# A change to a kernel

A Trainium2 kernel in Tile. Each change is traced through the code before it is run; then its result is given, and at the end why.

## The inputs

From the reference program:

~~~python
D_MODEL = 1024
BATCH = 1
SEQ = 1024
DEPTH = 1
CHUNK = 64
HEAD_DIM = 64
EPS = 1e-6
ROPE_THETA = 10000.0
A_HEADS = 4
A_LEFT_CHUNKS = 8
A_BAND = (A_LEFT_CHUNKS + 1) * CHUNK
REL_CLIP = 128
B_HEADS = 4
IDX_HEADS = 4
IDX_DIM = 64
TOPK_MAX = 256
Q_BLOCK = 128
C_WIDTH = 512
C_BLOCKS = 8
C_BLOCK_DIM = C_WIDTH // C_BLOCKS
C_CONV = 4
LRU_C = 8.0
N_BRANCH = 3
A_WIDTH = A_HEADS * HEAD_DIM
B_WIDTH = B_HEADS * HEAD_DIM
MIX_WIDTH = A_WIDTH + B_WIDTH + C_WIDTH
D_FF = -(-8 * D_MODEL // (3 * 256)) * 256
IN_SPLITS = (A_WIDTH, A_WIDTH, A_WIDTH,
             B_WIDTH, B_WIDTH, B_WIDTH,
             IDX_HEADS * IDX_DIM, IDX_DIM, IDX_HEADS,
             C_WIDTH, C_WIDTH,
             N_BRANCH * D_MODEL)
D_IN = sum(IN_SPLITS)
kernel_name = "hybrid_chunk_attn_dsa_rglru_gated"
~~~

The reference program's inputs, by name, type and shape:

~~~text
x: float32 [1, 1024, 1024]
g_mix: float32 [1, 1024]
w_in: float32 [1, 1024, 5956]
qk_gain_a: float32 [1, 2, 64]
rel_bias: float32 [1, 4, 257]
qk_gain_b: float32 [1, 2, 64]
g_idx_k: float32 [1, 64]
conv_w: float32 [1, 4, 512]
conv_b: float32 [1, 512]
lru_wa: float32 [1, 8, 64, 64]
lru_ba: float32 [1, 512]
lru_wx: float32 [1, 8, 64, 64]
lru_bx: float32 [1, 512]
lru_lambda: float32 [1, 512]
b_gate: float32 [1, 3072]
w_branch: float32 [1, 1024, 1024]
w_out: float32 [1, 1024, 1024]
g_ffn: float32 [1, 1024]
w_ffn_in: float32 [1, 1024, 5632]
w_ffn_out: float32 [1, 2816, 1024]
~~~

## The kernel

This version passes the check below. Parts that the changes do not touch are left out, as marked.

~~~python
from contextlib import ExitStack
import numpy as np
import concourse.bass as bass
import concourse.tile as tile
from concourse import mybir
from concourse._compat import with_exitstack
from concourse.masks import make_identity
F32 = mybir.dt.float32
F32R = mybir.dt.float32r
I32 = mybir.dt.int32
BF16 = mybir.dt.bfloat16
AF = mybir.ActivationFunctionType
OP = mybir.AluOpType
AX = mybir.AxisListType
PSUM = bass.MemoryType.PSUM
T = 1024
D = 1024
NT = 8
KD = 8
DFF = 2816
NF = DFF // 128
EPS = 1e-6
BIG = 1.0e30
TOPK = 256
W0AT = 1
BATCH = ((0, 2), (2, 2), (4, 4))
AHEAD = 2
NSLOT = 50
NRING = 7
NPAIR = 6
TILES = ((6, 3, 2, 4), (7, 5, 4))
ON_POOL = ('12', '21')
NPS = 0
YL = 3
ORDER = ("KAAGKKKAKKAKAKKKKKKAGGGAKKKKAYAKGGAGAKKKKKKKAKKKAZ"
         "AAAKKGKGZKKKKBCBGBCBCBCBBBZBBFBFBGGBBBBTTWFFWWFFWWW")
COL_AQ, COL_AK, COL_AV = 0, 256, 512
COL_BQ, COL_BK, COL_BV = 768, 1024, 1280
COL_IDX = 1536
COL_CX, COL_CY, COL_GT = 1860, 2372, 2884
SMALL = [("g_mix", 8), ("g_ffn", 8), ("conv_w", 16), ("conv_b", 4), ("bax", 8), ("lam", 4),
# ... lines 42 to 46 left out
NSMALL = _o
class Slots:
    of = {}
    def __init__(self, pool, slots):
        self.pool = pool
        self.free_list = list(slots)
        n = len(self.free_list)
        self.low = n
        self.n = 0
    def get(self, shape=(128, 1024), dtype=F32, name="w"):
        i = self.free_list.pop(0)
        self.low = min(self.low, len(self.free_list))
        self.n += 1
        t = self.pool.tile(list(shape), dtype, name=f"{name}_{self.n}", tag=f"s{i}", padded_shape=None)
        self.of[id(t)] = (i, t)
        return t
    def free(self, *tiles):
        for t in tiles:
            i, _ = self.of.pop(id(t))
            self.free_list.append(i)
@with_exitstack
def hybrid_kernel(ctx: ExitStack, tc: tile.TileContext, x, small, cs, bias_a, lru_w, w_idx, w_zg, w_c, w_g, w_b,
                  w_o, w_fi, w_fo, out):
    nc = tc.nc
    V, S, G, PE = nc.vector, nc.scalar, nc.gpsimd, nc.tensor
    const = ctx.enter_context(tc.tile_pool(name="const", bufs=1))
    arena = ctx.enter_context(tc.tile_pool(name="arena", bufs=1))
    dram = ctx.enter_context(tc.tile_pool(name="dram", bufs=1, space=bass.MemoryType.DRAM))
    sl = Slots(arena, range(NRING, NSLOT))
    ring = Slots(arena, range(NRING))
    ident = const.tile([128, 128], F32, name="ident")
    make_identity(nc, ident)
    sm = const.tile([128, NSMALL], F32, name="sm")
    nc.sync.dma_start(sm, small)
    y_dram = [dram.tile([128, T], F32, name=f"yd{n}") for n in range(8)]
    def smc(name, j=0, n=1):
        o, _ = SMALL_OFF[name]
        return sm[:, o + j:o + j + n]
    def split(raw, hi, lo, eng=None):
        S.activation(hi, raw, AF.Copy)
        (eng or V).tensor_tensor(lo, raw, hi.bitcast(F32), op=OP.subtract)
    def load_split(src, shape, name, sl=None, pin=False):
        sl = ring if sl is None else sl
        raw = sl.get(shape, F32, name + "r")
        ins = nc.sync.dma_start(raw, src)
        if pin:
            tc.keep_in_program_order(ins)
        hi = sl.get(shape, F32R, name + "h")
        lo = sl.get(shape, F32R, name + "l")
        split(raw, hi, lo)
        sl.free(raw)
        return hi, lo
    def mm3(o, lh, ll, rh, rl, first, last, **kw):
        PE.matmul(o, lhsT=lh, rhs=rh, start=first, stop=False, **kw)
        PE.matmul(o, lhsT=lh, rhs=rl, start=False, stop=False, **kw)
        PE.matmul(o, lhsT=ll, rhs=rh, start=False, stop=last, **kw)
    def rsqrt(dst, src, n, scale, eng=None):
        E = G if eng is None else eng
        v = const.tile([128, n], F32, name="rs_v", tag=f"rsv{n}", bufs=2)
        y = const.tile([128, n], F32, name="rs_y", tag=f"rsy{n}", bufs=2)
        t = const.tile([128, n], F32, name="rs_t", tag=f"rst{n}", bufs=2)
        E.tensor_scalar(v, src, scale, EPS, op0=OP.mult, op1=OP.add)
# ... lines 109 to 118 left out
    ps = tc.tile_pool(name="ps", bufs=1, space=PSUM)
    psum = ps.__enter__()
    def gbank(shape=(128, 512)):
        return psum.tile(list(shape), F32, name="G", tag="G", bufs=2)
    def sbank(shape=(128, 1024)):
        return psum.tile(list(shape), F32, name="S", tag="S", bufs=2)
    def tbank(shape=(128, 512)):
        return psum.tile(list(shape), F32, name="T", tag="T", bufs=2)
    ss_x = const.tile([128, NT], F32, name="ss_x")
    rs_x = const.tile([128, NT], F32, name="rs_x")
# ... lines 129 to 131 left out
    def load_w0():
        for k0, kn in W0K:
            raw = ring.get((128, kn, 324), F32, "w0r")
            nc.sync.dma_start(raw, w_idx[:, k0:k0 + kn, :])
            w0r.append(raw)
    def split_w0():
        for (k0, kn), raw in zip(W0K, w0r):
            hi, lo = ring.get((128, kn, 324), F32R, "w0h"), ring.get((128, kn, 324), F32R, "w0l")
            split(raw, hi, lo)
            ring.free(raw)
            w0.append((k0, kn, hi, lo))
    xts = []
    for t in range(NT):
        xt = sl.get((128, D), F32, "x")
# ... lines 146 to 173 left out
    def bc(ap, n):
        a = list(ap.ap)
        return bass.AP(tensor=ap.tensor, offset=ap.offset, ap=[a[0], *a[1:-1], [0, n], a[-1]])
    LO, HI = slice(0, 64), slice(64, 128)
    def stack(p, e, o, scale=None):
        for dst, own, other in ((e, LO, HI), (o, HI, LO)):
            if scale is None:
                S.activation(dst[own], p[own], AF.Copy)
                V.tensor_sub(dst[other], p[own], dst[own].bitcast(F32))
            else:
                S.activation(dst[own], p[own], AF.Copy, scale=scale[own])
                V.scalar_tensor_tensor(dst[other], p[own], scale[own], dst[own].bitcast(F32), op0=OP.mult,
                                       op1=OP.subtract)
    def both(p, kh, kl, scale=None):
        for e, own in enumerate((LO, HI)):
            for half in (LO, HI):
# ... lines 190 to 199 left out
    def dots(sb, q, kh, kl, k0, w):
        o = 128 if w == 640 else 0
        segs = [(0, min(512 - o, max(w, 256)))]
        if w > 512 - o:
            segs.append((512 - o, w))
        for c0, c1 in segs:
            PE.matmul(sb[:, o + c0:o + c1], lhsT=q, rhs=kh[:, k0 + c0:k0 + c1], start=True, stop=False)
            PE.matmul(sb[:, o + c0:o + c1], lhsT=q, rhs=kl[:, k0 + c0:k0 + c1], start=False, stop=True)
        return sb[:, o:o + w]
    iw = const.tile([128, NT, 4], F32, name="iw")
    qi = [sl.get((128, T), F32R, "qi") for _ in range(4)]
    kih, kil = sl.get((128, T), F32R, "kih"), sl.get((128, T), F32R, "kil")
    for g in range(2):
# ... lines 213 to 230 left out
        ssk = const.tile([128, 4], F32, name="ssk", bufs=2)
        V.tensor_reduce(ssk, sq, axis=AX.X, op=OP.add)
        rsk = const.tile([128, 4], F32, name="rsk", bufs=2)
# ... lines 234 to 255 left out
        pt = tbank((128, 4, 128))
# ... lines 257 to 279 left out
    def z_group(gi):
        ws = [load_split(w_zg[gi, kk], (128, 4, 256), "wz") for kk in range(2)]
        return ws
    def z_mm(ws, p, t):
        for k in range(KD):
            hh, hl = hT[k]
            wh, wl = ws[k // 4]
            mm3(p, hh[:, 128 * t:128 * t + 128], hl[:, 128 * t:128 * t + 128], wh[:, k % 4], wl[:, k % 4],
                k == 0, k == KD - 1)
    def z_batch(ws, g, name):
        z = sl.get((128, 4, 4, 64), F32, name)
        for a in range(2):
            p = gbank((128, 2, 256))
            for j in range(2):
                z_mm(ws, p[:, j], 4 * g + 2 * a + j)
            S.activation(z[:, 2 * a:2 * a + 2].rearrange("p t h d -> p (t h d)"), p.rearrange("p t c -> p (t c)"),
                         AF.Copy)
        return z
    def head_rstd(z):
        sq = sl.get((128, 16, 64), F32, "sq")
        S.activation(sq, z.rearrange("p t h d -> p (t h) d"), AF.Square)
        s16 = const.tile([128, 16], F32, name="s16", bufs=2)
        V.tensor_reduce(s16, sq, axis=AX.X, op=OP.add)
        r16 = const.tile([128, 16], F32, name="r16", bufs=2)
        rsqrt(r16, s16, 16, 1.0 / 64)
        sl.free(sq)
        V.tensor_mul(z.rearrange("p t h d -> p (t h) d"), z.rearrange("p t h d -> p (t h) d"),
                     r16[:, :, None].to_broadcast([128, 16, 64]))
# ... lines 308 to 322 left out
    def done(ws):
        for wh, wl in ws:
            ring.free(wh, wl)
    ga8 = const.tile([128, 1], F32, name="ga8")
    V.tensor_scalar(ga8, smc("ga", 0), 0.125, None, op0=OP.mult)
    def qk_A(gi):
        ws = z_group(gi)
        r = []
        for g in range(2):
            z = z_batch(ws, g, "zA")
            head_rstd(z)
            r.append(z)
        done(ws)
        return r
    def v_group(gi):
        ws = z_group(gi)
        r = [z_batch(ws, g, "v") for g in range(2)]
        done(ws)
        return r
    zA = [qk_A(0)]
    vA = v_group(2)
    def steps_zA():
        zA.append(qk_A(1))
        yield
    def attention(i, b0, pr, qk, v, mask, yT, isB=False):
# ... lines 348 to 350 left out
        PT = []
        for e in range(2):
            h = 2 * pr + e
            sb = dots(sbank(), q[e][:, 128 * i:128 * i + 128], kh[e], kl[e], 128 * b0, w)
            P = sl.get((128, 1024), F32, "P")
            nm = const.tile([128, 1], F32, name="nm", bufs=4)
            V.tensor_tensor_reduce(P[:, 0:w], sb, mask(h), -1.0, 3.0e38, op0=OP.add,
                                   op1=OP.min, accum_out=nm)
            sm_ = const.tile([128, 1], F32, name="sum", bufs=4)
            S.activation(P[:, 0:w], P[:, 0:w], AF.Exp, bias=nm, scale=-1.0, accum_out=sm_)
            rc = const.tile([128, 1], F32, name="rc", bufs=4)
# ... lines 362 to 380 left out
    def steps_A():
        for pr in range(2):
# ... lines 383 to 389 left out
            for i in range(NT):
# ... lines 391 to 401 left out
                yield
    def softplus_neg(dst, lam, n):
        w = sl.get((128, T), F32, "sp_w")
        z, az, kf, f, e, t, u, ki = (w[:, n * q:n * q + n] for q in range(8))
# ... lines 406 to 408 left out
        V.tensor_scalar(az, az, 87.0, None, op0=OP.min)
        V.tensor_scalar(ki, az, 1.4426950408889634, None, op0=OP.mult)
# ... lines 411 to 421 left out
        V.tensor_scalar(t, e, 2.0, None, op0=OP.add)
# ... lines 423 to 430 left out
        V.tensor_scalar(z, z, 0.0, None, op0=OP.max)
        V.scalar_tensor_tensor(dst, e, 2.0, z, op0=OP.mult, op1=OP.add)
        sl.free(w)
    sp = const.tile([128, 4], F32, name="sp")
    softplus_neg(sp, smc("lam", 0, 4), 4)
    sp2 = const.tile([128, 4], F32, name="sp2")
    V.tensor_scalar(sp2, sp, 2.0, None, op0=OP.mult)
    spm4 = const.tile([128, 4], F32, name="spm4")
    V.tensor_scalar(spm4, sp, -4.0, None, op0=OP.mult)
    hb = const.tile([128, 32], F32, name="hb")
    V.tensor_scalar(hb[:, 0:8], smc("bax", 0, 8), 0.5, None, op0=OP.mult)
    V.tensor_scalar(hb[:, 8:32], smc("b_gate", 0, 24), 0.5, None, op0=OP.mult)
    def load_split_col(src, name):
        return load_split(src, (128, KD, 128), name)
    def z_col(w, half):
        p = gbank()
        for k in range(KD):
            hh, hl = hT[k]
            mm3(p, w[0][:, k], w[1][:, k], hh[:, 512 * half:512 * half + 512], hl[:, 512 * half:512 * half + 512],
                k == 0, k == KD - 1)
        return p
# ... lines 452 to 502 left out
    gq8 = const.tile([128, 64], F32, name="gq8")
    G.tensor_scalar(gq8, smc("gb", 0, 64), 0.125, None, op0=OP.mult)
    gk = smc("gb", 64, 64)
    def bm(ap, n):
        return ap[:, None, :].to_broadcast([128, n, ap.shape[-1]])
# ... lines 508 to 544 left out
    nbig = const.tile([128, 1], F32, name="nbig")
    V.memset(nbig, -BIG)
    junk_v = const.tile([128, T], mybir.dt.uint8, name="junk_v")
    junk_s = const.tile([128, T], mybir.dt.int8, name="junk_s")
    class Chain:
        def __init__(self, eng, tl, n):
            self.eng, self.every = eng, tl
            self.tiles = {}
# ... lines 553 to 563 left out
        def take(self, n):
            self.tl, self.n = self.every[:n], n
            for name, t in self.tiles.items():
                setattr(self, name, t[:, 0:n])
        def col(self, name, dt):
            if name not in self.tiles:
                self.tiles[name] = const.tile([128, len(self.every)], dt, name=name + self.eng)
            return self.tiles[name][:, 0:len(self.tl) if hasattr(self, "tl") else None]
        def count_v(self, ap, op, keep=False, keys=None, junk=None):
            outs = []
            for j, i in enumerate(self.tl):
                o = sl.get((128, T), F32, "cj") if keep else junk if keys else junk_v
                V.tensor_scalar(o[:, 0:(i + 1) * 128], (keys or score)[i], ap[:, j:j + 1], 0.0, op0=op, op1=OP.add,
                                accum_out=self.cnt[:, j:j + 1])
                outs.append(o)
            return outs
# ... lines 580 to 631 left out
        slots = [sl.get((128, 2 * T), BF16, "key") for _ in range(2)]
        keys, at = {}, [0, 0]
# ... lines 634 to 661 left out
    m2 = const.tile([128, 384], BF16, name="m2")
    m01 = const.tile([128, 256], BF16, name="m01")
# ... lines 664 to 681 left out
    g_dram = [dram.tile([128, T], F32, name=f"gd{n}") for n in range(24)]
    gates = list(range(24))
    def gate_bias(n):
        return hb[:, 8 + 8 * (n % 3) + n // 3:9 + 8 * (n % 3) + n // 3]
    def steps_G():
        while len(gates) > NPAIR * 2:
            n = gates.pop(0)
            w = load_split_col(w_g[n], "wg")
            gt = ring.get((128, T), F32, "gate")
            for hf in range(2):
                p = z_col(w, hf)
                S.activation(gt[:, 512 * hf:512 * hf + 512], p, AF.Tanh, scale=0.5, bias=gate_bias(n))
            nc.gpsimd.dma_start(g_dram[n], gt)
            ring.free(gt, *w)
            yield
    tq = {}
    def steps_T():
        tmp = Slots(arena, sl.free_list[:4])
        sl.free_list = sl.free_list[4:]
        for kp in range(2):
# ... lines 702 to 704 left out
            for nm, k0, half in (("12", 0, 1), ("11", 0, 0), ("22", 4, 1), ("21", 4, 0)):
                q[nm] = tmp.get((128, 2, 512), F32, "tq")
                for i in range(2):
                    hi, lo = (a[:, 512 * half:512 * half + 512].bitcast(F32) for a in hT[k0 + 2 * kp + i])
                    E = (G if nm in ON_POOL else V)
                    E.tensor_tensor(q[nm][:, i], hi, lo, op=OP.add)
            V.tensor_sub(q["11"], q["12"], q["11"])
            (G if "T3" in ON_POOL else V).tensor_tensor(q["12"], q["22"], q["12"], op=OP.subtract)
            V.tensor_sub(q["22"], q["22"], q["11"])
            (G if "T4" in ON_POOL else V).tensor_tensor(q["21"], q["21"], q["22"], op=OP.subtract)
# ... lines 715 to 719 left out
        sl.free_list = []
        p1_from[0] = ring
        yield
    nb_ = [0]
    def mbank():
        nb_[0] += 1
        return (gbank, tbank, sbank)[nb_[0] // 2 % 3]()[:, 0:512]
    p1, p1_from = {}, [sl]
    def quarter(name, k):
        if name in ("11", "21"):
            return (a[:, 0:512] for a in hT[k + 4 * (name == "21")])
        if name == "22":
            return (a[:, 512:1024] for a in hT[k + 4])
        return (a[:, k % 2] for a in tq[name, k // 2])
    def g_prod(w, i, name, bank_=None):
        p = (bank_ or mbank)()
        for k in range(4):
            mm3(p, w[0][:, i, k], w[1][:, i, k], *quarter(name, k), k == 0, k == 3)
        return p
    def split_g(raw, n, pool, eng=None):
        if n == 1:
            t = pool.get((128, 2, 4, 128), F32R, "gw")
            split(raw, t[:, 0:1], t[:, 1:2], eng)
            return t[:, 0:1], t[:, 1:2], t
        hi, lo = pool.get((128, n, 4, 128), F32R, "gwh"), pool.get((128, n, 4, 128), F32R, "gwl")
        split(raw, hi, lo, eng)
        return hi, lo, hi, lo
    def load_g(n, pool):
        a = pool.get((128, 2, 4, 128), F32, "ga")
        nc.sync.dma_start(a.rearrange("p h k c -> p (h k) c"), w_g[n])
        return a
    def gate_out(n, hf, t):
        S.activation(t, t, AF.Tanh, scale=0.5, bias=gate_bias(n))
        nc.gpsimd.dma_start(g_dram[n][:, 512 * hf:512 * hf + 512], t)
# ... lines 754 to 787 left out
            V.tensor_add(x, x, g_prod(w12, 1, "T2"))
            V.tensor_add(u, x, g_prod(w3, 0, "T3"))
# ... lines 790 to 793 left out
            V.tensor_add(u, u, g_prod(w22, 0, "T4"))
# ... lines 795 to 811 left out
    for hi, lo in hT:
        sl.free(hi, lo)
    hl = sl.free_list
    ring.free_list = rl[:4] + hl[:YL] + rl[4:11 - YL]
    sl.free_list = hl[YL:]
# ... lines 817 to 823 left out
    def load_gate(n):
        gt = sl.get((128, T), F32, "gl")
        tc.keep_in_program_order(nc.sync.dma_start(gt, g_dram[n]))
        return gt
# ... lines 828 to 832 left out
    M = [[None, None] for _ in range(4)]
    def load_wo(q):
        w = [sl.get((128, 2, 512), F32, "wo") for _ in range(2)]
        for kp in range(2):
            tc.keep_in_program_order(nc.sync.dma_start(w[kp], w_o[q, :, 2 * kp:2 * kp + 2]))
        return w
    def comb(dst, a, op, b, eng=G):
        for o, x_, y_ in zip(dst, a, b):
            eng.tensor_tensor(o, x_, y_, op=op)
    def o_split(a, w):
        r = []
        for src, pool in ((a, sl), (w, ring)):
            for kp in range(2):
                hi, lo = pool.get((128, 2, 512), F32R, "oh"), pool.get((128, 2, 512), F32R, "ol")
                split(src[kp], hi, lo)
                r.append((hi, lo))
        return r
# ... lines 850 to 879 left out
    for n in range(8):
        sl.free(*yT[n])
    ring.free_list += [sl.free_list.pop(0) for _ in range(1)]
    x2 = []
    for t in range(NT):
        xt = sl.get((128, D), F32, "x2")
        tc.keep_in_program_order(nc.sync.dma_start(xt, x[128 * t:128 * t + 128, :]))
        x2.append(xt)
    x2_dram = [dram.tile([128, D], F32, name=f"x2d{t}") for t in range(NT)]
    hb_ = {}
    ss2 = const.tile([128, NT], F32, name="ss2")
    rs2 = const.tile([128, NT], F32, name="rs2")
    def norm2(g):
        xn = []
        for t in range(4 * g, 4 * g + 4):
            j = sl.get((128, D), F32, "xn")
            S.activation(j, x2[t], AF.Square, accum_out=ss2[:, t:t + 1])
            rsqrt(rs2[:, t:t + 1], ss2[:, t:t + 1], 1, 1.0 / D, V)
            V.tensor_scalar(j, x2[t], rs2[:, t:t + 1], None, op0=OP.mult)
            nc.gpsimd.dma_start(x2_dram[t], x2[t])
            sl.free(x2[t])
            xn.append(j)
        return xn
    def evac2(xn, kp, at=None):
        raw = sl.get((128, 2, 512), F32, "h2r")
        for k in (2 * kp, 2 * kp + 1):
            p = bank((128, 4, 128), None if at is None else (at + k) % 4)
            for j in range(4):
                PE.transpose(p[:, j], xn[j][:, 128 * k:128 * k + 128], ident)
            S.activation(raw[:, k % 2], p.rearrange("p a b -> p (a b)"), AF.Copy, scale=smc("g_ffn", k))
        return raw
    def keep(name, g, raw):
        hb_[name, g] = (sl.get((128, 2, 512), F32R, "hh"), sl.get((128, 2, 512), F32R, "hl"))
        split(raw, *hb_[name, g])
    def trans2_first(xn):
        raws = [evac2(xn, kp, 0) for kp in range(4)]
        sl.free(*xn)
        for g in range(2):
            keep("11", g, raws[g])
            keep("21", g, raws[2 + g])
        return raws
    def trans2_second(xn, raws):
        pairs = [(evac2(xn, g), evac2(xn, 2 + g)) for g in range(2)]
        sl.free(*xn)
        for g in range(2):
            b11, b21 = raws[g], raws[2 + g]
            b12, b22 = pairs[g]
            t2 = sl.get((128, 2, 512), F32, "t2")
            V.tensor_sub(b11, b12, b11)
            G.tensor_tensor(b12, b22, b12, op=OP.subtract)
            V.tensor_sub(t2, b22, b11)
            G.tensor_tensor(b21, b21, t2, op=OP.subtract)
            for name, r in (("T2", t2), ("T3", b12), ("T1", b11), ("22", b22), ("T4", b21)):
                keep(name, g, r)
                sl.free(r)
    b22, b21 = load_wo(3), load_wo(2)
    A12, A21, A22 = ([M[kp + d][h] for kp in range(2)] for h, d in ((1, 2), (0, 0), (0, 2)))
    ss = [sl.get((128, 2, 512), F32, "s") for _ in range(2)]
    def o_prep(n):
        if n == "5":
            comb(ss, A21, OP.add, A22, V)
        elif n == "6":
            comb(ts, b22, OP.subtract, ts)
            comb(ss, ss, OP.subtract, A11, V)
        elif n == "4":
            comb(ts, ts, OP.subtract, b21)
        elif n == "7":
            comb(b12, b22, OP.subtract, b12)
            comb(A21, A11, OP.subtract, A21)
        elif n == "3":
            comb(ss, A12, OP.subtract, ss)
        r = o_split(*{"5": (ss, ts), "6": (ss, ts), "4": (A22, ts), "7": (A21, b12), "2": (A12, b21), "3": (ss, b22)}[n])
        for f in {"4": (A22, ts), "7": (A11, A21, b12), "3": (A12, ss, b21, b22)}.get(n, ()):
            sl.free(*f)
        return r
    adds = {"1": ((1, 0, 1),), "5": ((1, 1, 1), (0, 1, 1)), "6": ((1, 1, 1),), "4": ((0, 0, -1),),
            "7": ((0, 0, 1), (0, 1, 1)), "2": ((1, 0, 1),), "3": ((1, 1, 1),)}
    order = "1564723"
    nxt.append(o_prep("5"))
    ps.__exit__(None, None, None)
    ps = tc.tile_pool(name="ps2", bufs=1, space=PSUM)
    psum = ps.__enter__()
    nb_ = [0]
    def bank(shape=(128, 512), at=None):
        i = nb_[0] % 8 if at is None else at
        nb_[0] += at is None
        return psum.tile(list(shape), F32, name="B", tag=f"B{i}")
    for s_, n in enumerate(order):
        while len(nxt) < min(2 if s_ < 3 else 3, 7 - s_):
            nxt.append(o_prep(order[s_ + len(nxt)]))
        cur = nxt.pop(0)
        if n == "1":
            X = [bank(at=t) for t in range(4)]
# ... lines 973 to 990 left out
    xn = norm2(1)
    early, late = ring.free_list[:4], ring.free_list[4:]
    more = [sl.free_list.pop(0) for _ in range(14 - len(early) - len(late))]
    rw = Slots(arena, early[:2] + late[:6])
    rr = Slots(arena, early[2:] + more + late[6:])
    NH = NF // 2
    seq = [NH * f + kk for kk in range(NH) for f in range(2)]
    fw, al, be = {}, {}, {}
    act = {(NH - 1, h): None for h in range(2)}
    act_dram = [dram.tile([128, 2, 2, 512], F32, name=f"ad{j}") for j in range(NF // 2)]
    def split_w(raw, n):
        hi, lo = rw.get((128, n, 4, 128), F32R, "fwh"), rw.get((128, n, 4, 128), F32R, "fwl")
        split(raw, hi, lo)
        return hi, lo
    def load_a(j):
        a = rr.get((128, 2, 4, 128), F32, "fa")
        nc.sync.dma_start(a.rearrange("p h k c -> p (h k) c"), w_fi[j, 0])
        fw[j] = (a, split_w(a, 2))
    def prod(w, i, name):
        p = bank()
        for k in range(4):
            hi, lo = hb_[name, k // 2]
            mm3(p, w[0][:, i, k], w[1][:, i, k], hi[:, k % 2], lo[:, k % 2], k == 0, k == 3)
        return p
    def ffn_first(j):
        load_a(j)
        al[j] = sl.get((128, 2, 512), F32, "al")
        be[j] = sl.get((128, 2, 512), F32, "be")
        w = fw[j][1]
        S.activation(al[j][:, 0], prod(w, 0, "11"), AF.Copy)
        V.tensor_add(be[j][:, 0], al[j][:, 0], prod(w, 1, "21"))
        rw.free(*w)
    def ffn_rest(j):
        a = fw[j][0]
        b = rr.get((128, 2, 4, 128), F32, "fb")
        nc.sync.dma_start(b.rearrange("p h k c -> p (h k) c"), w_fi[j, 1])
        s12 = rr.get((128, 2, 4, 128), F32, "s12")
        s34 = rr.get((128, 2, 4, 128), F32, "s34")
        G.tensor_tensor(s12[:, 0], b[:, 0], b[:, 1], op=OP.add)
        G.tensor_tensor(s12[:, 1], s12[:, 0], a[:, 0], op=OP.subtract)
        G.tensor_tensor(s34[:, 0], a[:, 0], b[:, 0], op=OP.subtract)
        G.tensor_tensor(s34[:, 1], a[:, 1], s12[:, 1], op=OP.subtract)
        w12 = split_w(s12, 2)
        w34 = split_w(s34, 2)
        w22 = split_w(b[:, 1:2], 1)
        rr.free(a, b, s12, s34)
        x, y = al[j], be[j]
        V.tensor_add(x[:, 0], x[:, 0], prod(w12, 1, "T2"))
        V.tensor_add(x[:, 1], x[:, 0], prod(w34, 0, "T3"))
        p5 = prod(w12, 0, "T1")
        V.tensor_add(y[:, 1], x[:, 1], p5)
        V.tensor_add(x[:, 0], x[:, 0], p5)
        V.tensor_add(x[:, 0], x[:, 0], prod(w34, 1, "22"))
        V.tensor_add(x[:, 1], x[:, 1], prod(w22, 0, "T4"))
        rw.free(*w12, *w34, *w22)
        f, kk = j // NH, j % NH
        if kk < NH - 1:
            ga = sl.get((128, 2, 512), F32, "act")
            gv = [ga[:, hf] for hf in range(2)]
        else:
            if f == 0:
                for hf in range(2):
                    act[kk, hf] = sl.get((128, 2, 512), F32, "act")
            gv = [act[kk, hf][:, f] for hf in range(2)]
        for hf, (g_, u_) in enumerate(((y[:, 0], x[:, 1]), (x[:, 0], y[:, 1]))):
            S.activation(gv[hf], g_, AF.Tanh, scale=0.5)
            V.scalar_tensor_tensor(gv[hf], gv[hf], 1.0, g_, op0=OP.add, op1=OP.mult)
            V.tensor_mul(gv[hf], gv[hf], u_)
        sl.free(x, y)
        if kk < NH - 1:
            nc.gpsimd.dma_start(act_dram[kk][:, :, f], ga)
            sl.free(ga)
    for n in range(2):
        ffn_first(seq[n])
    trans2_second(xn, raws2)
    for n in range(NF):
        ffn_rest(seq[n])
        if n + 2 < NF:
            ffn_first(seq[n + 2])
        if n + 3 == NF:
            fore, sl.free_list = sl.free_list, []
            for nm in ("11", "21"):
                for g in range(2):
                    sl.free(*hb_.pop((nm, g)))
            sl.free_list, fore = fore, sl.free_list
    for pair in hb_.values():
        sl.free(*pair)
    ring = Slots(arena, fore + rw.free_list + rr.free_list[:4])
    sl.free_list = rr.free_list[4:] + sl.free_list
    order = [0, 1, NH - 1] + list(range(2, NH - 1))
    def load_act(n, h):
        if n < NH and order[n] != NH - 1:
            kk = order[n]
            act[kk, h] = sl.get((128, 2, 512), F32, "act")
            tc.keep_in_program_order(nc.sync.dma_start(act[kk, h], act_dram[kk][:, h]))
    def load_x(t):
        xt = sl.get((128, D), F32, "xr")
        tc.keep_in_program_order(nc.sync.dma_start(xt, x2_dram[t]))
        xr.append(xt)
    def load_w(kk, q0, q1):
        w = {}
        for q in range(q0, q1, 2):
            n = min(2, q1 - q)
            t = ring.get((128, n, 512), F32, "fo")
            tc.keep_in_program_order(nc.sync.dma_start(t, w_fo[kk, :, q:q + n]))
            for i in range(n):
                w[q + i] = t[:, i]
            w["t", q] = t
        return w
    def free_w(w):
        ring.free(*[t for q, t in w.items() if isinstance(q, tuple)])
    def split_into(src, n):
        hi, lo = ring.get((128, n, 512), F32R, "foh"), ring.get((128, n, 512), F32R, "fol")
        for dst, r in src:
            split(r, hi[:, dst], lo[:, dst])
        return hi, lo
    TT = lambda e, o, a, b, op: e.tensor_tensor(o, a, b, op=op)
    ADD, SUB = OP.add, OP.subtract
    both_ = slice(0, 2)
    xr = []
    def prep1(n, kk):
        if n == 0:
            load_act(0, 0)
        B = load_w(kk, 0, 2)
        load_act(n + 1, 0)
        if n >= 6:
            load_x(n - 6)
        if n >= 8:
            load_act(n - 8, 1)
        w = split_into([(both_, B["t", 0])], 2)
        free_w(B)
        return split_into([(both_, act[kk, 0])], 2), w
    def prep2(n, kk):
        B = load_w(kk, 1, 4)
        load_act(n + 3, 1)
        if n < 3:
            load_x(n + 5)
        ts = ring.get((128, 2, 512), F32, "T12")
        TT(G, ts[:, 0], B[2], B[1], SUB)
        TT(G, ts[:, 1], B[3], ts[:, 0], SUB)
        free_w(B)
        ss = ring.get((128, 2, 512), F32, "S12")
        TT(G, ss[:, 0], act[kk, 1][:, 0], act[kk, 1][:, 1], ADD)
        TT(V, ss[:, 1], ss[:, 0], act[kk, 0][:, 0], SUB)
        w = split_into([(both_, ts)], 2)
        a = split_into([(both_, ss)], 2)
        ring.free(ts, ss)
        return a, w
    def prep3(n, kk):
        B = load_w(kk, 0, 4)
        ts = ring.get((128, 2, 512), F32, "T34")
        TT(G, ts[:, 1], B[2], B[1], SUB)
        TT(V, ts[:, 1], B[3], ts[:, 1], SUB)
        TT(V, ts[:, 1], ts[:, 1], B[0], SUB)
        TT(G, ts[:, 0], B[3], B[2], SUB)
        free_w(B)
        ss = ring.get((128, 512), F32, "S3")
        TT(V, ss, act[kk, 0][:, 0], act[kk, 1][:, 0], SUB)
        w = split_into([(both_, ts)], 2)
        a = split_into([(0, ss), (1, act[kk, 1][:, 1])], 2)
        ring.free(ts, ss)
        return a, w
    def prep4(n, kk):
        B = load_w(kk, 3, 4)
        ss = ring.get((128, 512), F32, "S4")
        TT(G, ss, act[kk, 1][:, 0], act[kk, 1][:, 1], ADD)
        TT(V, ss, ss, act[kk, 0][:, 0], SUB)
        TT(G, ss, act[kk, 0][:, 1], ss, SUB)
        w = split_into([(0, B[3])], 1)
        free_w(B)
        a = split_into([(0, ss)], 1)
        ring.free(ss)
        return a, w
    plan = [
        (prep1, ((0, 0, 1), (1, 1, 0)), ((0, 0, 0, 1), (1, 0, 0, 1))),
        (prep2, ((0, 1, 1), (1, 0, 0)), ((0, 0, 1, 1), (1, 0, 1, 1), (1, 1, 1, 1, G))),
        (prep3, ((0, 0, 0), (1, 1, 1)), ((1, 1, 0, -1), (0, 1, 0, 1), (0, 1, 1, 1, G))),
        (prep4, ((1, 0, 0),), ((1, 0, 1, 1),)),
    ]
    last_of = {(h, c): max(m for m, p in enumerate(plan) if any(q[1:3] == (h, c) for q in p[2]))
               for h in range(2) for c in range(2)}
    steps = [(m, n) for m in range(4) for n in range(NH)]
    ready = []
    def prepare(s):
        if s < len(steps):
            m, n = steps[s]
            ready.append(plan[m][0](n, order[n]))
    for s in range(AHEAD):
        prepare(s)
    banks = [None, None]
    for s, (m, n) in enumerate(steps):
        prepare(s + AHEAD)
        a, w = ready.pop(0)
        prods = plan[m][1]
        for b, i, j in (prods[::-1] if m == 2 and n == NH - 1 else prods):
            on = b == 0 and m > 0
            if n == 0 and not on:
                banks[b] = [bank(at=4 * b + t) for t in range(4)]
            for t in range(4):
                c = slice(128 * t, 128 * t + 128)
                mm3(banks[b][t], a[0][:, i, c], a[1][:, i, c], w[0][:, j], w[1][:, j], n == 0 and not on, n == NH - 1,
                    skip_group_check=True)
        ring.free(*a, *w)
        if n < NH - 1:
            continue
        for b in dict.fromkeys(q[0] for q in plan[m][2]):
            for t in range(4):
                for b_, h, c, sign, *eng in plan[m][2]:
                    if b_ != b:
                        continue
                    cols = slice(512 * c, 512 * c + 512)
                    o = xr[4 * h + t][:, cols]
                    if eng:
                        tmp = ring.get((128, 512), F32, "pt")
                        S.activation(tmp, banks[b][t], AF.Copy, scale=0.5 * sign)
                        G.tensor_tensor(o, o, tmp, op=OP.add)
                        ring.free(tmp)
                    else:
                        V.scalar_tensor_tensor(o, banks[b][t], 0.5 * sign, o, op0=OP.mult, op1=OP.add)
                    if last_of[h, c] == m and not (m == 2 and b == 1):
                        (nc.sync if m == 3 else nc.scalar).dma_start(out[128 * (4 * h + t):128 * (4 * h + t) + 128, cols], o)
    sl.free(*act.values(), *xr)
    ps.__exit__(None, None, None)
_INV = np.array([
# ... lines 1215 to 1219 left out
def _rope_tables():
    ang = np.arange(T, dtype=np.float32)[:, None] * _INV[None, :]
    c = np.cos(ang.astype(np.float64)).astype(np.float32)
    s = np.sin(ang.astype(np.float64)).astype(np.float32)
    tab = np.stack([np.concatenate([c, c], 1), np.concatenate([-s, s], 1)], 1)
    return tab.reshape(NT, 128, 2, 64).transpose(1, 0, 2, 3)
def _layout(i):
    cols = lambda v, n: v.reshape(n, 128).T
    rows = lambda v: np.broadcast_to(v.reshape(1, -1), (128, v.size))
    ga = i["qk_gain_a"][0]
# ... lines 1230 to 1256 left out
    fo = i["w_ffn_out"][0].reshape(2, NF // 2, 128, 2, 512)
    fo = np.stack([fo[1, :, :, 0], fo[0, :, :, 0], fo[0, :, :, 1], fo[1, :, :, 1]], 2)
# ... lines 1259 to 1263 left out
_ARGS = ["x", "small", "cs", "bias_a", "lru_w", "w_idx", "w_zg", "w_c", "w_g", "w_b", "w_o", "w_fi", "w_fo"]
def kernel(**inputs):
# ... lines 1266 to 1270 left out
    for name in _ARGS:
        a = np.ascontiguousarray(laid[name])
        arrays["in_" + name] = a
        args.append(nc.dram_tensor("in_" + name, a.shape, mybir.dt.from_np(a.dtype), kind="ExternalInput").ap())
    args.append(nc.dram_tensor("out_y", (T, D), F32, kind="ExternalOutput").ap())
# ... lines 1276 to 1280 left out
~~~

## The check

Each version is built for the chip and then run in the instruction-level simulator with its race detector on. The run must end, and the outputs must be finite and agree with the reference within bounds. A version can fail by a data race, a semaphore race, a deadlock, NaN or inf, wrong values, a read of memory that it has not written, or a refusal by the build. The simulator fills memory that was never written with NaN and refuses most reads of bytes that still belong to an earlier tile. Tile gives a tile its slot at its first write; tiles of one tag take their slots in the order in which the code first writes them, while other ready work may be reordered; a deadlock over slots is found when the kernel is built.

## Change 1, to the kernel above

~~~diff
--- before.py
+++ after.py
@@ -24,7 +24,7 @@
 TOPK = 256
 W0AT = 1
 BATCH = ((0, 2), (2, 2), (4, 4))
-AHEAD = 2
+AHEAD = 4
 NSLOT = 50
 NRING = 7
 NPAIR = 6
@@ -995,31 +995,42 @@
     rr = Slots(arena, early[2:] + more + late[6:])
     NH = NF // 2
     seq = [NH * f + kk for kk in range(NH) for f in range(2)]
-    fw, al, be = {}, {}, {}
-    act = {(NH - 1, h): None for h in range(2)}
-    act_dram = [dram.tile([128, 2, 2, 512], F32, name=f"ad{j}") for j in range(NF // 2)]
+    fw, gx, xb = {}, {}, {}
+    pair_dram = [[dram.tile([128, 2, 512], F32, name=f"pd{m}_{kk}") for kk in range(NH)] for m in range(3)]
+    s4_dram = [dram.tile([128, 2, 512], F32, name=f"s4d{q}") for q in range((NH + 1) // 2)]
     def split_w(raw, n):
+        if n == 1:
+            t = rw.get((128, 2, 4, 128), F32R, "fw")
+            split(raw, t[:, 0:1], t[:, 1:2])
+            return t[:, 0:1], t[:, 1:2], t
         hi, lo = rw.get((128, n, 4, 128), F32R, "fwh"), rw.get((128, n, 4, 128), F32R, "fwl")
         split(raw, hi, lo)
-        return hi, lo
+        return hi, lo, hi, lo
     def load_a(j):
         a = rr.get((128, 2, 4, 128), F32, "fa")
         nc.sync.dma_start(a.rearrange("p h k c -> p (h k) c"), w_fi[j, 0])
         fw[j] = (a, split_w(a, 2))
-    def prod(w, i, name):
-        p = bank()
+    def prod(w, i, name, p, first=True, last=True):
         for k in range(4):
             hi, lo = hb_[name, k // 2]
-            mm3(p, w[0][:, i, k], w[1][:, i, k], hi[:, k % 2], lo[:, k % 2], k == 0, k == 3)
+            mm3(p, w[0][:, i, k], w[1][:, i, k], hi[:, k % 2], lo[:, k % 2], k == 0 and first, k == 3,
+                skip_group_check=True)
         return p
+    nx_, ny_ = [0], [0]
+    def xbank():
+        nx_[0] += 1
+        return bank(at=nx_[0] % 3)
+    def ybank():
+        ny_[0] += 1
+        return bank(at=3 + ny_[0] % 5)
     def ffn_first(j):
         load_a(j)
-        al[j] = sl.get((128, 2, 512), F32, "al")
-        be[j] = sl.get((128, 2, 512), F32, "be")
+        g = gx[j] = sl.get((128, 2, 512), F32, "gx")
         w = fw[j][1]
-        S.activation(al[j][:, 0], prod(w, 0, "11"), AF.Copy)
-        V.tensor_add(be[j][:, 0], al[j][:, 0], prod(w, 1, "21"))
-        rw.free(*w)
+        xb[j] = prod(w, 0, "11", xbank())
+        S.activation(g[:, 0], xb[j], AF.Copy)
+        V.tensor_add(g[:, 0], g[:, 0], prod(w, 1, "21", ybank()))
+        rw.free(*w[2:])
     def ffn_rest(j):
         a = fw[j][0]
         b = rr.get((128, 2, 4, 128), F32, "fb")
@@ -1034,32 +1045,49 @@
         w34 = split_w(s34, 2)
         w22 = split_w(b[:, 1:2], 1)
         rr.free(a, b, s12, s34)
-        x, y = al[j], be[j]
-        V.tensor_add(x[:, 0], x[:, 0], prod(w12, 1, "T2"))
-        V.tensor_add(x[:, 1], x[:, 0], prod(w34, 0, "T3"))
-        p5 = prod(w12, 0, "T1")
-        V.tensor_add(y[:, 1], x[:, 1], p5)
-        V.tensor_add(x[:, 0], x[:, 0], p5)
-        V.tensor_add(x[:, 0], x[:, 0], prod(w34, 1, "22"))
-        V.tensor_add(x[:, 1], x[:, 1], prod(w22, 0, "T4"))
-        rw.free(*w12, *w34, *w22)
         f, kk = j // NH, j % NH
-        if kk < NH - 1:
-            ga = sl.get((128, 2, 512), F32, "act")
-            gv = [ga[:, hf] for hf in range(2)]
-        else:
-            if f == 0:
-                for hf in range(2):
-                    act[kk, hf] = sl.get((128, 2, 512), F32, "act")
-            gv = [act[kk, hf][:, f] for hf in range(2)]
-        for hf, (g_, u_) in enumerate(((y[:, 0], x[:, 1]), (x[:, 0], y[:, 1]))):
-            S.activation(gv[hf], g_, AF.Tanh, scale=0.5)
-            V.scalar_tensor_tensor(gv[hf], gv[hf], 1.0, g_, op0=OP.add, op1=OP.mult)
-            V.tensor_mul(gv[hf], gv[hf], u_)
-        sl.free(x, y)
-        if kk < NH - 1:
-            nc.gpsimd.dma_start(act_dram[kk][:, :, f], ga)
-            sl.free(ga)
+        if f == 0:
+            act[0], act[1] = (sl.get((128, 2, 512), F32, "act") for _ in range(2))
+        g, x = gx[j], xb[j]
+        a0, a1 = act[0][:, f], act[1][:, f]
+        prod(w12, 1, "T2", x, False)
+        S.activation(g[:, 1], x, AF.Copy)
+        p5 = prod(w12, 0, "T1", ybank())
+        S.activation(a1, p5, AF.Copy)
+        gate(g[:, 0])
+        prod(w34, 0, "T3", x, False)
+        V.tensor_add(a1, a1, x)
+        prod(w34, 1, "22", p5, False)
+        V.tensor_add(g[:, 1], g[:, 1], p5)
+        gate(g[:, 1])
+        prod(w22, 0, "T4", x, False)
+        V.tensor_mul(a0, g[:, 0], x)
+        V.tensor_mul(a1, a1, g[:, 1])
+        for w in (w12, w34, w22):
+            rw.free(*w[2:])
+        sl.free(g)
+        if f == 0:
+            return
+        (a11, a12), (a21, a22) = ((act[h][:, 0], act[h][:, 1]) for h in range(2))
+        s = sl.get((128, 2, 512), F32, "ss")
+        if kk % 2 == 0:
+            act["s4"] = sl.get((128, 2, 512), F32, "s4")
+        s4 = act["s4"]
+        nc.gpsimd.dma_start(pair_dram[0][kk], act[0])
+        V.tensor_add(s[:, 0], a21, a22)
+        V.tensor_sub(s[:, 1], s[:, 0], a11)
+        V.tensor_sub(a21, a11, a21)
+        V.tensor_sub(s4[:, kk % 2], a12, s[:, 1])
+        nc.gpsimd.dma_start(pair_dram[1][kk], s)
+        nc.gpsimd.dma_start(pair_dram[2][kk], act[1])
+        sl.free(act[0], act[1], s)
+        if kk % 2 or kk == NH - 1:
+            n = kk % 2 + 1
+            nc.gpsimd.dma_start(s4_dram[kk // 2][:, 0:n], s4[:, 0:n])
+            sl.free(s4)
+    act = {}
+    def gate(t):
+        S.activation(t, t, AF.Silu)
     for n in range(2):
         ffn_first(seq[n])
     trans2_second(xn, raws2)
@@ -1075,141 +1103,144 @@
             sl.free_list, fore = fore, sl.free_list
     for pair in hb_.values():
         sl.free(*pair)
-    ring = Slots(arena, fore + rw.free_list + rr.free_list[:4])
-    sl.free_list = rr.free_list[4:] + sl.free_list
-    order = [0, 1, NH - 1] + list(range(2, NH - 1))
-    def load_act(n, h):
-        if n < NH and order[n] != NH - 1:
-            kk = order[n]
-            act[kk, h] = sl.get((128, 2, 512), F32, "act")
-            tc.keep_in_program_order(nc.sync.dma_start(act[kk, h], act_dram[kk][:, h]))
+    ring = Slots(arena, fore + rw.free_list + rr.free_list + sl.free_list[:9])
+    sl.free_list = sl.free_list[9:]
+    def load(t, src):
+        tc.keep_in_program_order(nc.sync.dma_start(t, src))
+        return t
+    def split_pair(raw, n=2):
+        if n == 1:
+            t = ring.get((128, 2, 512), F32R, "fo")
+            split(raw, t[:, 0:1], t[:, 1:2])
+            return t[:, 0:1], t[:, 1:2], t
+        hi, lo = ring.get((128, 2, 512), F32R, "foh"), ring.get((128, 2, 512), F32R, "fol")
+        split(raw, hi, lo)
+        return hi, lo, hi, lo
+    xr, b34 = [], {}
     def load_x(t):
-        xt = sl.get((128, D), F32, "xr")
-        tc.keep_in_program_order(nc.sync.dma_start(xt, x2_dram[t]))
-        xr.append(xt)
-    def load_w(kk, q0, q1):
-        w = {}
-        for q in range(q0, q1, 2):
-            n = min(2, q1 - q)
-            t = ring.get((128, n, 512), F32, "fo")
-            tc.keep_in_program_order(nc.sync.dma_start(t, w_fo[kk, :, q:q + n]))
-            for i in range(n):
-                w[q + i] = t[:, i]
-            w["t", q] = t
-        return w
-    def free_w(w):
-        ring.free(*[t for q, t in w.items() if isinstance(q, tuple)])
-    def split_into(src, n):
-        hi, lo = ring.get((128, n, 512), F32R, "foh"), ring.get((128, n, 512), F32R, "fol")
-        for dst, r in src:
-            split(r, hi[:, dst], lo[:, dst])
-        return hi, lo
-    TT = lambda e, o, a, b, op: e.tensor_tensor(o, a, b, op=op)
-    ADD, SUB = OP.add, OP.subtract
-    both_ = slice(0, 2)
-    xr = []
-    def prep1(n, kk):
-        if n == 0:
-            load_act(0, 0)
-        B = load_w(kk, 0, 2)
-        load_act(n + 1, 0)
-        if n >= 6:
-            load_x(n - 6)
-        if n >= 8:
-            load_act(n - 8, 1)
-        w = split_into([(both_, B["t", 0])], 2)
-        free_w(B)
-        return split_into([(both_, act[kk, 0])], 2), w
-    def prep2(n, kk):
-        B = load_w(kk, 1, 4)
-        load_act(n + 3, 1)
-        if n < 3:
-            load_x(n + 5)
+        xr.append(load(sl.get((128, D), F32, "xr"), x2_dram[t]))
+    def split_act(m, kk):
+        raw = load(ring.get((128, 2, 512), F32, "fa"), pair_dram[m][kk])
+        a = split_pair(raw)
+        ring.free(raw)
+        return a
+    def weights(kk, q):
+        return load(ring.get((128, 2, 512), F32, "fw"), w_fo[kk, :, q:q + 2])
+    def prep1(kk):
+        B = weights(kk, 0)
+        a = split_act(0, kk)
+        if kk > 2:
+            load_x(kk - 3)
+        w = split_pair(B)
+        ring.free(B)
+        return a, w
+    def prep2(kk):
+        B = ring.get((128, 512), F32, "fw")
+        load(B, w_fo[kk, :, 1])
+        b34[kk] = load(sl.get((128, 2, 512), F32, "fw2"), w_fo[kk, :, 2:4])
+        a = split_act(1, kk)
         ts = ring.get((128, 2, 512), F32, "T12")
-        TT(G, ts[:, 0], B[2], B[1], SUB)
-        TT(G, ts[:, 1], B[3], ts[:, 0], SUB)
-        free_w(B)
-        ss = ring.get((128, 2, 512), F32, "S12")
-        TT(G, ss[:, 0], act[kk, 1][:, 0], act[kk, 1][:, 1], ADD)
-        TT(V, ss[:, 1], ss[:, 0], act[kk, 0][:, 0], SUB)
-        w = split_into([(both_, ts)], 2)
-        a = split_into([(both_, ss)], 2)
-        ring.free(ts, ss)
+        V.tensor_sub(ts[:, 0], b34[kk][:, 0], B)
+        V.tensor_sub(ts[:, 1], b34[kk][:, 1], ts[:, 0])
+        w = split_pair(ts)
+        ring.free(ts, B)
         return a, w
-    def prep3(n, kk):
-        B = load_w(kk, 0, 4)
+    def prep3(kk):
+        B = weights(kk, 0)
+        a = split_act(2, kk)
         ts = ring.get((128, 2, 512), F32, "T34")
-        TT(G, ts[:, 1], B[2], B[1], SUB)
-        TT(V, ts[:, 1], B[3], ts[:, 1], SUB)
-        TT(V, ts[:, 1], ts[:, 1], B[0], SUB)
-        TT(G, ts[:, 0], B[3], B[2], SUB)
-        free_w(B)
-        ss = ring.get((128, 512), F32, "S3")
-        TT(V, ss, act[kk, 0][:, 0], act[kk, 1][:, 0], SUB)
-        w = split_into([(both_, ts)], 2)
-        a = split_into([(0, ss), (1, act[kk, 1][:, 1])], 2)
-        ring.free(ts, ss)
+        V.tensor_sub(ts[:, 0], b34[kk][:, 1], b34[kk][:, 0])
+        V.tensor_add(ts[:, 1], ts[:, 0], B[:, 1])
+        V.tensor_sub(ts[:, 1], ts[:, 1], B[:, 0])
+        w = split_pair(ts)
+        ring.free(ts, B)
         return a, w
-    def prep4(n, kk):
-        B = load_w(kk, 3, 4)
-        ss = ring.get((128, 512), F32, "S4")
-        TT(G, ss, act[kk, 1][:, 0], act[kk, 1][:, 1], ADD)
-        TT(V, ss, ss, act[kk, 0][:, 0], SUB)
-        TT(G, ss, act[kk, 0][:, 1], ss, SUB)
-        w = split_into([(0, B[3])], 1)
-        free_w(B)
-        a = split_into([(0, ss)], 1)
-        ring.free(ss)
+    def prep4(kk):
+        if kk % 2 == 0:
+            s4[0] = load(ring.get((128, 2, 512), F32, "fa"), s4_dram[kk // 2])
+        a = split_pair(s4[0][:, kk % 2:kk % 2 + 1], 1)
+        if kk % 2 or kk == NH - 1:
+            ring.free(s4[0])
+        w = split_pair(b34[kk][:, 1:2], 1)
+        sl.free(b34[kk])
         return a, w
+    s4 = [None]
     plan = [
-        (prep1, ((0, 0, 1), (1, 1, 0)), ((0, 0, 0, 1), (1, 0, 0, 1))),
-        (prep2, ((0, 1, 1), (1, 0, 0)), ((0, 0, 1, 1), (1, 0, 1, 1), (1, 1, 1, 1, G))),
-        (prep3, ((0, 0, 0), (1, 1, 1)), ((1, 1, 0, -1), (0, 1, 0, 1), (0, 1, 1, 1, G))),
-        (prep4, ((1, 0, 0),), ((1, 0, 1, 1),)),
+        (prep1, ((0, 0, 1), (1, 1, 0))),
+        (prep2, ((0, 1, 1), (1, 0, 0))),
+        (prep3, ((0, 0, 0), (1, 1, 1))),
+        (prep4, ((1, 0, 0),)),
     ]
-    last_of = {(h, c): max(m for m, p in enumerate(plan) if any(q[1:3] == (h, c) for q in p[2]))
-               for h in range(2) for c in range(2)}
-    steps = [(m, n) for m in range(4) for n in range(NH)]
+    steps = [(m, kk) for m in range(4) for kk in range(NH)]
     ready = []
     def prepare(s):
         if s < len(steps):
-            m, n = steps[s]
-            ready.append(plan[m][0](n, order[n]))
+            m, kk = steps[s]
+            ready.append(plan[m][0](kk))
+    def quad(h, t, c):
+        return xr[4 * h + t][:, 512 * c:512 * c + 512]
+    def add_bank(p, h, t, c, sign=1.0):
+        o = quad(h, t, c)
+        V.scalar_tensor_tensor(o, p, sign, o, op0=OP.mult, op1=OP.add)
+    def store(h, t, c, eng):
+        r = 128 * (4 * h + t)
+        eng.dma_start(out[r:r + 128, 512 * c:512 * c + 512], quad(h, t, c))
+    def after(m, b, t, p):
+        if m == 0:
+            add_bank(p, 0, t, 0)
+            if b == 1:
+                store(0, t, 0, nc.scalar)
+        elif m == 1 and b == 0:
+            add_bank(p, 0, t, 1)
+        elif m == 1:
+            tmp = ring.get((128, 512), F32, "pt")
+            S.activation(tmp, p, AF.Copy)
+            for h in range(2):
+                V.tensor_add(quad(h, t, 1), quad(h, t, 1), tmp)
+            ring.free(tmp)
+        elif m == 2 and b == 1:
+            add_bank(p, 1, t, 0, -1.0)
+        elif m == 2:
+            add_bank(p, 1, t, 0)
+            store(1, t, 0, nc.scalar)
+            add_bank(p, 1, t, 1)
+            store(1, t, 1, nc.scalar)
+        else:
+            add_bank(p, 0, t, 1)
+            store(0, t, 1, nc.sync)
+    def products(ops, m, kk, b, i, j, t):
+        a, w = ops
+        c = slice(128 * t, 128 * t + 128)
+        mm3(banks[b][t], a[0][:, i, c], a[1][:, i, c], w[0][:, j], w[1][:, j], kk == 0 and (b == 1 or m == 0),
+            kk == NH - 1, skip_group_check=True)
     for s in range(AHEAD):
         prepare(s)
     banks = [None, None]
-    for s, (m, n) in enumerate(steps):
+    LATE = 4
+    for s, (m, kk) in enumerate(steps):
         prepare(s + AHEAD)
-        a, w = ready.pop(0)
+        if m == 3 and kk > NH - LATE:
+            continue
         prods = plan[m][1]
-        for b, i, j in (prods[::-1] if m == 2 and n == NH - 1 else prods):
-            on = b == 0 and m > 0
-            if n == 0 and not on:
+        for b, i, j in (prods[::-1] if m == 2 and kk == NH - 1 else prods):
+            if kk == 0 and (b == 1 or m == 0):
                 banks[b] = [bank(at=4 * b + t) for t in range(4)]
+            if m == 3 and kk == NH - LATE:
+                for t in range(4):
+                    for n in range(LATE):
+                        if n >= len(ready):
+                            prepare(s + AHEAD + 1 + n - len(ready))
+                        products(ready[n], m, kk + n, b, i, j, t)
+                    after(m, b, t, banks[b][t])
+                continue
             for t in range(4):
-                c = slice(128 * t, 128 * t + 128)
-                mm3(banks[b][t], a[0][:, i, c], a[1][:, i, c], w[0][:, j], w[1][:, j], n == 0 and not on, n == NH - 1,
-                    skip_group_check=True)
-        ring.free(*a, *w)
-        if n < NH - 1:
-            continue
-        for b in dict.fromkeys(q[0] for q in plan[m][2]):
-            for t in range(4):
-                for b_, h, c, sign, *eng in plan[m][2]:
-                    if b_ != b:
-                        continue
-                    cols = slice(512 * c, 512 * c + 512)
-                    o = xr[4 * h + t][:, cols]
-                    if eng:
-                        tmp = ring.get((128, 512), F32, "pt")
-                        S.activation(tmp, banks[b][t], AF.Copy, scale=0.5 * sign)
-                        G.tensor_tensor(o, o, tmp, op=OP.add)
-                        ring.free(tmp)
-                    else:
-                        V.scalar_tensor_tensor(o, banks[b][t], 0.5 * sign, o, op0=OP.mult, op1=OP.add)
-                    if last_of[h, c] == m and not (m == 2 and b == 1):
-                        (nc.sync if m == 3 else nc.scalar).dma_start(out[128 * (4 * h + t):128 * (4 * h + t) + 128, cols], o)
-    sl.free(*act.values(), *xr)
+                products(ready[0], m, kk, b, i, j, t)
+            if kk == NH - 1:
+                for t in range(4):
+                    after(m, b, t, banks[b][t])
+        for a, w in (ready if m == 3 and kk == NH - LATE else [ready.pop(0)]):
+            ring.free(*a[2:], *w[2:])
+    sl.free(*xr)
     ps.__exit__(None, None, None)
 _INV = np.array([
     0x3f800000, 0x3f3ff911, 0x3f0ff59a, 0x3ed7e89b, 0x3ea1e89b, 0x3e72d423, 0x3e361887, 0x3e088d77,
~~~

### Trace

**Step 1. The hunks in order.**
- `AHEAD` goes from 2 to 4.
- `fw, al, be` become `fw, gx, xb`. `act_dram` becomes `pair_dram` (3 by 11) and `s4_dram` (6).
- `split_w` with n == 1 packs hi and lo into one slot and returns the slots from index 2 on.
- `prod` takes a PSUM tile `p` and the flags `first` and `last`. `xbank` rotates tags B0 to B2 and `ybank` B3 to B7.
- `ffn_first` keeps its first product in PSUM as `xb[j]`. `gx[j]` is its only `sl` slot.
- `ffn_rest` accumulates T2, T3 and T4 onto `xb[j]` and "22" onto `p5`. It gates with Silu, forms S1, S2, S3 and S4, and writes them to DRAM.
- The last phase gets new slot lists, new prep functions, no factor 0.5, `after`, and a `LATE` tail.

**Step 2. `split_w` and the `rw`/`rr` slots.** `ffn_rest` takes w12 (2), w34 (2) and w22 (1), so 5. `rw` is `early[:2] + late[:6]`, at most 8. The frees use `w[2:]`, which gives (hi, lo) or the single `t`. In `rr`, two live `a` tiles plus b, s12 and s34 make 5, with `b` freed in the same function. The previous code needed the same 5, and `rw` needed 6. Nothing runs short.

**Step 3. `sl` during the FFN.** `gx` holds at most 2, `act` 2, `s` 1 and `s4` 1, so 6. The old code held `al` and `be` for two columns (4), `act` (2) and `ga`, so 7. The new demand is lower.

**Step 4. PSUM accumulation on `xb[j]`.** `prod(w, 0, "11", xbank())` starts with `first=True`, so its k == 0 matmul clears the bank's bits. The later `prod(w12, 1, "T2", x, False)` has no start and adds where the bits are set, as the Trainium skill's PSUM page states. The `S.activation(g[:, 0], xb[j], AF.Copy)` between them only reads. The arithmetic is P1, then P1+T2, then +T3, then +T4 in one bank. `g[:, 1]` is (P1+T2) + (T1+22), and `a1` is T1 + (P1+T2+T3). The old code had `y[:, 1]` = x1+p5, `x[:, 0]` = P1+T2+p5+22, and `x[:, 1]` = P1+T2+T3+T4. The values agree, provided the bank keeps its tile from `ffn_first(j)` to `ffn_rest(j)`.

**Step 5. Who else takes these bank tags in that interval?** The unchanged order is:

`for n in range(2): ffn_first(seq[n])`
`trans2_second(xn, raws2)`
`for n in range(NF): ffn_rest(seq[n])`

First trip: `nx_[0]` becomes 1, so `xb[seq[0]]` = `xb[0]` sits on B1. Second trip: `nx_[0]` becomes 2, so `xb[seq[1]]` = `xb[11]` sits on B2. The y products take B4 and B5 and are fully read within `ffn_first`.

`trans2_second` then runs `pairs = [(evac2(xn, g), evac2(xn, 2 + g)) for g in range(2)]`. Each `evac2` has `at` None and calls `bank((128, 4, 128), None)` twice, so there are 2·2·2 = 8 calls. With `at is None`, `bank` uses `i = nb_[0] % 8` and increments `nb_[0]`. Whatever value the left-out lines leave in `nb_[0]`, eight consecutive calls visit all of B0 to B7. B1 and B2 are among them.

**Step 6. Can the transposes take B1 before `ffn_rest` finishes with it?** The pool is `tc.tile_pool(name="ps2", bufs=1, space=PSUM)` and the tag is `B{i}`, so B1 has one slot. The transpose tile on B1 is first written, in code order, after `xb[0]`, so it needs the release of `xb[0]`. A tile is released only after all its accessors. Those of `xb[0]` include `prod(w12, 1, "T2", x, False)`, `prod(w34, 0, "T3", x, False)`, `prod(w22, 0, "T4", x, False)` and `V.tensor_mul(a0, g[:, 0], x)` in `ffn_rest(0)`.

**Step 7. What do those accessors need?** `prod(..., "T2", ...)` reads `hb_["T2", 0]` and `hb_["T2", 1]`. These come from `keep(name, g, r)` on `t2`, where `V.tensor_sub(t2, b22, b11)` follows `V.tensor_sub(b11, b12, b11)`. There `b12, b22 = pairs[g]`, the outputs of exactly those eight evacuations. Across g = 0 and 1 the T2 operand draws on k = 0 to 7, hence on all eight banks.

The circle is: transpose on B1, waits for the release of `xb[0]`, which waits for T2 on `xb[0]`, which waits for `hb_["T2"]`, which waits for the evacuation of the transpose on B1. B2 and `xb[11]` form the same circle. Reordering of ready work does not break it, since each link is a data or slot dependency.

**Step 8. Was the old code free of this?** There, `ffn_first` read each `bank()` tile at once into `al` and `be` in SBUF, so no PSUM tile was alive across `trans2_second`. The interval is new in this change.

**Step 9. Final phase slots.** `fore` is 8 (two names, two g, hi and lo). `ring` becomes 8+8+6+9 = 31 if `rw` and `rr` total 14. Five prepared steps at 4 slots plus about 3 transients make 23. `sl` needs 8 `xr` and 11 `b34`, so 19. With 28 + 8 in `sl` before, minus 8 and 9, it holds 19. That is exact but enough, if the left-out lines leave 36 there.

**Step 10. Final phase values.** w_fo holds B21, B11, B12, B22. `prep2` gives T1 = B12−B11 and T2 = B22−T1. `prep3` gives B22−B12 and B22−B12+B11−B21, equal to the old. `a21` is overwritten with a11−a21 only after S1 has read it. Silu replaces g·(1+tanh(g/2)), which is twice silu, matching the dropped 0.5. `load_x` runs for kk = 3 to 10, so t = 0 to 7, before the first `after` at m = 0, kk = 10. With m = 2 the reversed products do b = 1 first, so `store(1, t, 0)` follows both additions. These agree.

**Step 11. The tail.** At m = 3, kk = 7, `ready` holds kk = 7 to 10, and further `prepare` calls fall past the end. The single product there goes to bank set 1, its last matmul at kk = 10 has stop set, and the loop skips kk > 7. No fault is seen.

**Step 12. Weighing.** One fault stands: the slot circle between `xb[0]`/`xb[11]` and the eight rotating transpose banks. It holds for every value of `nb_[0]` and every schedule, and it is met while slots are allotted, before any value is computed. The forecast is a deadlock found when the kernel is built.

Verdict before the run: it deadlocks (chance of passing: 4 in 100).

### Result

The version deadlocked.

~~~text
DeadlockException: Deadlock detected!
Tile fb_15_9154 (needed by I-9155, InstDMACopy from kernel.py::1037) is waiting for a slot of tag 's44' of pool 'arena' (bufs=1); all of that tag's slots are held by fa_6_8862.
Tile fb_19_9286 (needed by I-9287, InstDMACopy from kernel.py::1037) is waiting for a slot of tag 's9' of pool 'arena' (bufs=1); all of that tag's slots are held by fa_10_8994.
Tile fw_16_8913 (needed by I-8914, InstActivation from kernel.py::86) is waiting for a slot of tag 's8' of pool 'arena' (bufs=1); all of that tag's slots are held by fwl_8_8785.
Tile fa_14_9119 (needed by I-9120, InstDMACopy from kernel.py::1011) is waiting for a slot of tag 's15' of pool 'arena' (bufs=1); all of that tag's slots are held by s34_9_8900.
Tile fwh_17_8996 (needed by I-8998, InstActivation from kernel.py::86) is waiting for a slot of tag 's5' of pool 'arena' (bufs=1); all of that tag's slots are held by fw_9_8788.
Tile B_8677 (needed by I-8678, InstMatmult from kernel.py::908) is waiting for a slot of tag 'B1' of pool 'ps2' (bufs=1); all of that tag's slots are held by B_8607.
Tile B_8684 (needed by I-8685, InstMatmult from kernel.py::908) is waiting for a slot of tag 'B2' of pool 'ps2' (bufs=1); all of that tag's slots are held by B_8642.
Tile hh_494_8760 (needed by I-8762, InstActivation from kernel.py::86) is waiting for a slot of tag 's11' of pool 'arena' (bufs=1); all of that tag's slots are held by xn_470_8523.
Tile fwh_14_8909 (needed by I-8911, InstActivation from kernel.py::86) is waiting for a slot of tag 's23' of pool 'arena' (bufs=1); all of that tag's slots are held by fwl_6_8781.
Tile gx_502_8868 (needed by I-8882, InstActivation from kernel.py::1031) is waiting for a slot of tag 's0' of pool 'arena' (bufs=1); all of that tag's slots are held by h2r_476_8696.
Tile fwl_13_8906 (needed by I-8908, InstTensorTensor from kernel.py::87) is waiting for a slot of tag 's6' of pool 'arena' (bufs=1); all of that tag's slots are held by fwh_5_8780.
[cut]
~~~

## Trying a fix

Step 7 found it: `B_8677` and `B_8684` wait for B1 and B2, held by `B_8607` and `B_8642`, which fit `xb[0]` and `xb[11]`. The second transposes need B3 to B7. Separately, `prep4(10)` loads an unwritten half of `s4_dram[5]`; that load is bounded too.

~~~diff
--- before.py
+++ after.py
@@ -904,5 +904,5 @@
         raw = sl.get((128, 2, 512), F32, "h2r")
         for k in (2 * kp, 2 * kp + 1):
-            p = bank((128, 4, 128), None if at is None else (at + k) % 4)
+            p = bank((128, 4, 128), None if at is None else at + k % 4)
             for j in range(4):
                 PE.transpose(p[:, j], xn[j][:, 128 * k:128 * k + 128], ident)
@@ -920,5 +920,5 @@
         return raws
     def trans2_second(xn, raws):
-        pairs = [(evac2(xn, g), evac2(xn, 2 + g)) for g in range(2)]
+        pairs = [(evac2(xn, g, 4), evac2(xn, 2 + g, 4)) for g in range(2)]
         sl.free(*xn)
         for g in range(2):
@@ -1158,5 +1158,7 @@
     def prep4(kk):
         if kk % 2 == 0:
-            s4[0] = load(ring.get((128, 2, 512), F32, "fa"), s4_dram[kk // 2])
+            n = min(2, NH - kk)
+            s4[0] = ring.get((128, 2, 512), F32, "fa")
+            load(s4[0][:, 0:n], s4_dram[kk // 2][:, 0:n])
         a = split_pair(s4[0][:, kk % 2:kk % 2 + 1], 1)
         if kk % 2 or kk == NH - 1:
~~~

The eight transposes now use B4 to B7, whose earlier y products are read inside `ffn_first`; B1 and B2 stay with `xb` until `ffn_rest`. `trans2_first` with `at` 0 keeps B0 to B3. No slot count changes. The bounded load reads only the half written at kk = 10. What remains is a fault that the deadlock hid: the Silu values, or a second circle in the cut part of the message. Passing is likely. Chance of passing: 80 in 100.

The patched version passed the check.

The run confirms that moving the eight evacuations to B4 to B7 removes the circle for the check; the patched version was not run on a chip. "need B3 to B7" is too narrow: B0 is free too until the third `xbank` call. "whose earlier y products" fits B4 and B5 only. The patch cures the fault and gives up rotation over eight banks for four. The bounded load was not tested alone.

## Why change 1 failed

Each `B` tag of `ps2` has one slot, as `bufs=1` and the message show, and Tile releases a tile only after all its accessors. Before the change no PSUM tile of `ffn_first` outlived its read into `al` or `be`.

The second fault has another rule: only bytes that were written may be loaded. `act_dram` was filled for both `f` before any load of it; `s4_dram[5]` gets one half.

On a chip. The build stops while the instructions are being ordered, so no program exists and nothing reaches a chip.

The trace in hindsight. The forecast was right, by the real cause; steps 5 to 7 decided it, and the message names B1 and B2 as step 5 computed.

Step 3 is false twice: "so 6" is 5, because `sl.free(g)` precedes the get of `s`; "so 7" is 6, because `ga` is taken only for `kk < NH - 1` and `act` only for the last `kk`.

Step 11, "No fault is seen", and step 12, "One fault stands", miss one: for kk = 10 only `s4_dram[5][:, 0:1]` is written, but `prep4` loads all of it. The patched version loads `0:n`; the failing version's load was not run.

Step 9 rests on left-out lines, but the patched version keeps the same slot lists and `AHEAD` and passed, so the slots suffice. Its "about 3 transients" are 2 at the peak, `B` and `ts`, so 23 is 22.

To carry over. When a change keeps a tile alive across a call, check whether that call takes the tile's tag with no slot to spare, and whether any later access of the tile, a read or a write, needs that call's output. When a producer writes only part of a tile on some trip, check that the consumer's load for that trip reads no more than that part and what other trips wrote before the load.
